# A change to a kernel

A Trainium2 kernel in raw Bass for eight cores. Each change is traced through the code before it is run; then its result is given, and at the end why.

## The inputs

From the reference program:

~~~python
D_MODEL = 1024
BATCH = 1
SEQ = 256
DEPTH = 2
CHUNK = 64
N_MIXERS = 2
EPS = 1e-6
NEG_INF = -1e30
SG_BLOCK = 128
SG_GROUPS = 8
SG_HALF = 3 * D_MODEL
SG_GROUP_DIM = SG_HALF // SG_GROUPS
ATT_HEADS = 16
ATT_KV_HEADS = 4
ATT_HEAD_DIM = 64
ATT_GROUP = ATT_HEADS // ATT_KV_HEADS
WINDOW = 128
W_CHUNKS = WINDOW // CHUNK
BAND = W_CHUNKS * CHUNK
REL_BUCKETS = 32
REL_MAX_DIST = 128
PEER_HEADS = 8
PEER_NKEYS = 128
PEER_EXPERTS = PEER_NKEYS * PEER_NKEYS
PEER_TOPK = 16
PEER_DK = 256
PEER_DK_HALF = PEER_DK // 2
PEER_TOKEN_BLOCK = 128
N_A_LAYERS = (DEPTH + 1) // 2
N_B_LAYERS = DEPTH // 2
kernel_name = "hybrid_gmlp_swa_sink_peer"
_drawn_inputs = setup_inputs
def setup_inputs(seed: int = 0) -> dict:
    key = jax.random.key(seed)
    ks = iter(jax.random.split(key, 32))
    def nrm(shape, scale):
        return jax.random.normal(next(ks), shape, jnp.float32) * scale
    D = D_MODEL
    qkv_w = (ATT_HEADS + 2 * ATT_KV_HEADS) * ATT_HEAD_DIM
    return {
        "x": nrm((BATCH, SEQ, D), 1.0),
        "rel_bias": nrm((REL_BUCKETS, ATT_HEADS), 0.5),
        "norm_mix_g": 1.0 + nrm((DEPTH, D), 0.02),
        "norm_ffn_g": 1.0 + nrm((DEPTH, D), 0.02),
        "norm_out_g": 1.0 + nrm((D,), 0.02),
        "sg_w_in": nrm((N_A_LAYERS, D, 2 * SG_HALF), D ** -0.5),
        "sg_b_in": nrm((N_A_LAYERS, 2 * SG_HALF), 0.02),
        "sg_ln_g": 1.0 + nrm((N_A_LAYERS, SG_HALF), 0.02),
        "sg_ln_b": nrm((N_A_LAYERS, SG_HALF), 0.02),
        "sg_w_s": nrm((N_A_LAYERS, SG_GROUPS, SG_BLOCK, SG_BLOCK), SG_BLOCK ** -0.5),
        "sg_b_s": 1.0 + nrm((N_A_LAYERS, SG_GROUPS, SG_BLOCK), 0.02),
        "sg_w_out": nrm((N_A_LAYERS, SG_HALF, D), SG_HALF ** -0.5),
        "sg_b_out": nrm((N_A_LAYERS, D), 0.02),
        "att_w_qkv": nrm((N_B_LAYERS, D, qkv_w), D ** -0.5),
        "att_b_qkv": nrm((N_B_LAYERS, qkv_w), 0.02),
        "att_sinks": nrm((N_B_LAYERS, ATT_HEADS), 0.5),
        "att_w_o": nrm((N_B_LAYERS, ATT_HEADS * ATT_HEAD_DIM, D), (ATT_HEADS * ATT_HEAD_DIM) ** -0.5),
        "att_b_o": nrm((N_B_LAYERS, D), 0.02),
        "peer_w_query": nrm((DEPTH, D, PEER_HEADS * PEER_DK), D ** -0.5),
        "peer_b_query": nrm((DEPTH, PEER_HEADS * PEER_DK), 0.02),
        "peer_sub_keys": nrm((DEPTH, PEER_HEADS, 2, PEER_NKEYS, PEER_DK_HALF), PEER_DK_HALF ** -0.5),
        "peer_u": nrm((DEPTH, PEER_EXPERTS, D), D ** -0.5),
        "peer_v": nrm((DEPTH, PEER_EXPERTS, D), PEER_TOPK ** -0.5),
    }
def setup_inputs(seed=0):
    import zlib
    import numpy as np
    out = dict(_drawn_inputs(seed))
    spreads = {}
    factors = {'norm_ffn_g': 7.975,
     'norm_out_g': 23.535,
     'sg_ln_g': 9.944,
     'sg_ln_b': 10.501,
     'sg_b_s': 8.764,
     'att_b_qkv': 17.845,
     'att_sinks': 23.055,
     'att_b_o': 15.491,
     'peer_b_query': 8.075,
     'sg_b_out': 4.469,
     'rel_bias': 4.946}
    for name, (base, spread) in spreads.items():
        noise = np.random.default_rng([zlib.crc32(name.encode()), seed]).standard_normal(out[name].shape)
        drawn = base * np.exp(spread * noise) if base else spread * noise
        out[name] = __import__('jax').numpy.asarray(drawn.astype(out[name].dtype))
    for name, factor in factors.items():
        out[name] = (out[name] * factor).astype(out[name].dtype)
    return out
~~~

## The kernel

This version passes the check below. Parts that the changes do not touch are left out, as marked.

~~~python
from contextlib import ExitStack
import concourse.bass as bass
from concourse import mybir
F32 = mybir.dt.float32
F32R = mybir.dt.float32r
U32 = mybir.dt.uint32
ACT = mybir.ActivationFunctionType
ALU = mybir.AluOpType
AX = mybir.AxisListType
CORES = 8
P = 128
D = 1024
T = 256
CHUNK = 64
OWN = CHUNK
COPIES = P // OWN
DC = D // P
# ... lines 18 to 34 left out
PEER_HEADS = 8
KEYS = 128
EXPERTS = KEYS * KEYS
TOPK = 16
# ... lines 39 to 78 left out
QUARTER = D // COPIES
SLOTS = [PEER_HEADS * TOPK, PEER_HEADS * TOPK // COPIES]
UNITS = [n // TOPK for n in SLOTS]
SLOT0 = [0, SLOTS[0]]
# ... lines 83 to 101 left out
N_WIN, N_EXT, N_FFN0, N_MIX1, N_FFN1, N_OUT = range(6)
class Count:
    def __init__(self, eng, sem):
        self.eng, self.sem, self.n = eng, sem, 0
    def add(self, ins):
        ins.then_inc(self.sem, 1)
        self.n += 1
    def wait(self, but=0):
        self.eng.wait_ge(self.sem, self.n - but)
# ... lines 111 to 113 left out
def build(nc, a, out):
    with ExitStack() as ctx:
        def sem(name):
            return ctx.enter_context(nc.semaphore(name))
# ... lines 118 to 140 left out
        KB = 1024
# ... lines 142 to 161 left out
        dot = take("dot", [P, SLOTS[0]])
        act_v = take("act_v", [P, SLOTS[0]])
# ... lines 164 to 166 left out
        rstd = take("rstd", [P, 6])
# ... lines 168 to 187 left out
        hT, kv_bias, out_bias_q, gain_q = within(
            h0, h0 + 11 * KB, ("hT", [P, DC, P], F32), ("kv_bias", [P, HALF], F32), ("out_bias_q", [P, QUARTER], F32),
            ("gain_q", [P, QUARTER], F32))
# ... lines 191 to 198 left out
        work, cand, rest, spare, top_v, top_i, cand_v, cand_i, cand_ij, idx_ab, copies, aq_bias = within(
            u0, u0 + 9 * KB, ("work", [P, 2, TOPK, TOPK], F32), ("cand", [P, TOPK * TOPK], F32),
            ("rest", [P, TOPK * TOPK], F32), ("spare", [P, 2, KEYS], F32), ("top_v", [P, 2, TOPK], F32),
            ("top_i", [P, 2, TOPK], U32), ("cand_v", [P, TOPK], F32), ("cand_i", [P, TOPK], U32),
            ("cand_ij", [P, 2, TOPK], U32), ("idx_ab", [P, 2, TOPK], F32), ("copies", [P, COPIES, P], F32),
            ("aq_bias", [P, QUARTER], F32))
        g0 = region(9 * KB)
        bias_bc, = within(g0, g0 + 9 * KB, ("bias_bc", [P, V_GROUPS - PRESET, HALF], F32))
        gb, = within(g0, g0 + 9 * KB, ("gb", [P, GB, 2, GROUP_DIM], F32))
        scores, q_sb, qT, mask = within(g0, g0 + 9 * KB, ("scores", [P, SCORED, 2, KEYS], F32), ("q_sb", [P, 2, HEAD_COLS], F32),
                                        ("qT", [P, 2, 2, P], F32), ("mask", [P, P], F32))
        e0 = region(UV * 8 * KB)
        e1 = cursor[0]
        w_hi, w_lo = within(e0 + 32 * KB, e1, ("w_hi", [P, RING, D], F32R), ("w_lo", [P, RING, D], F32R))
        uv, = within(e0, e1, ("uv", [P, UV, 2 * D], F32))
        u_sb, v_win, v_ext = within(e0, e0 + 32 * KB, ("u_sb", [P, SG], F32), ("v_win", [P, SG], F32),
                                    ("v_ext", [P, V_HALF], F32))
        x_ext, h_ext, bias_rows, xT, ext_rstd, ext_ssq = within(
            e0, e0 + 12 * KB, ("x_ext", [P, HALF], F32), ("h_ext", [P, HALF], F32),
            ("bias_rows", [P, HALF], F32), ("xT", [P, DC, P], F32),
            ("ext_rstd", [P, EXT], F32), ("ext_ssq", [P, 1], F32))
        tail, = within(e0 + 30 * KB, e0 + 32 * KB, ("tail", [P, HALF], F32))
        kv_sb, kT, aq_sb, aqT, probs, probsT = within(
            e0, e0 + 16 * KB, ("kv_sb", [P, HALF], F32), ("kT", [P, 2, P], F32), ("aq_sb", [P, AQ_COLS], F32),
            ("aqT", [P, PAIRS, P], F32), ("probs", [P, LOGITS, P], F32), ("probsT", [P, LOGITS, P], F32))
        attT, xq, xg = within(e1 - 8 * KB, e1, ("attT", [P, DC, OWN], F32), ("xq", [P, QUARTER], F32),
                              ("xg", [P, QUARTER], F32))
        top, neg_top, total, sink_e = (take(n, [P, LOGITS]) for n in ("top", "neg_top", "total", "sink_e"))
        assert cursor[0] <= nc.sbuf_usable_end, (cursor[0], nc.sbuf_usable_end)
        ps = ctx.enter_context(nc.psum_tensor("ps", [P, 8, HALF], F32))
        ACC = 6
        OWN_ACC = 1
        SUMS = 3
        def half_cut(half):
            return slice(half * HALF, (half + 1) * HALF)
        PIECE = QUARTER // 2
        WO_BANK = (OWN_ACC, 2)
        def piece_cut(piece):
            return slice(piece * PIECE, (piece + 1) * PIECE)
        own_hT = hT[:, 0:PAIRS, :].rearrange("p c (j t) -> p c j t", t=OWN)
        yq = h[:, half_cut(1)]
        idle, active = role[:, 0:1], role[:, 1:2]
        raw_in = [sem(f"raw_in{s}") for s in range(RAW)]
        uv_in = [sem(f"uv_in{s}") for s in range(UV)]
        gb_in = [sem(f"gb_in{s}") for s in range(GB)]
        last_u_in = [sem(f"last_u_in{s}") for s in range(SPLIT)]
        keys1_in = sem("keys1_in")
        tail_set = sem("tail_set")
# ... lines 247 to 252 stand in the diff
        gain1_in = sem("gain1_in")
        pair_at_in = sem("pair_at_in")
        pair_row_done = sem("pair_row_done")
        pair_in = [sem(f"pair_in{s}") for s in range(RAW // 2)]
        x_in = [sem("x_in_win"), sem("x_in_ext")]
        gain_cols_in, xT_done, ext_ssq_done, ext_diag_done, ext_sum_mm, bcast_mm = (
            sem(n) for n in ("gain_cols_in", "xT_done", "ext_ssq_done", "ext_diag_done", "ext_sum_mm", "bcast_mm"))
        (ident_in, token_sum_in, gain_in, bias_rows_in, const_in, ws_rows_in, ws_in, keys_in,
         att_bias_in, att_rows_in, y_out) = (
            sem(n) for n in (
            "ident_in", "token_sum_in", "gain_in", "bias_rows_in", "const_in", "ws_rows_in", "ws_in",
            "keys_in", "att_bias_in", "att_rows_in", "y_out"))
        (hi_done, lo_done, pe_done, consts_set, own_sum_r_done, bias_hi_done, bias_lo_done, ssq_done,
         ssum_done, std_done, rstd_done, h_done, tr_done, hT_hi_done, hT_lo_done, hT_ext_done, hT_done,
         v_gelu, u_gelu, ext_stats_done, swap_mm, v_var_done, v_std_done, v_rstd_done, v_hat_done,
         sv_done, us_done, usT_mm, usT_hi_done, usT_lo_done, x_added,
         diag_rstd_done, q_done, qT_mm, qT_done, score_mm, score_done, first_done, unit_done, gate_sub,
         exp_done, dot_done, gelu_done, diag_done, slot_done, half_done, mask_added, rstd_mm, k_mm,
         aq_done, k_done, v_done, aqT_mm, kT_mm, aqT_done, kT_done, logit_mm, neg_top_done, sink_sum,
         prob_exp, probs_done, probsT_mm, probsT_done, pv_mm, attT_done, xq_done, xg_done, xq_ssq_done, out_ssq_done, ssq_mm,
         own_mm, y_done, dve_seq) = (
            sem(n) for n in (
            "hi_done", "lo_done", "pe_done", "consts_set", "own_sum_r_done", "bias_hi_done",
            "bias_lo_done", "ssq_done", "ssum_done", "std_done", "rstd_done", "h_done", "tr_done",
            "hT_hi_done", "hT_lo_done", "hT_ext_done", "hT_done", "v_gelu", "u_gelu", "ext_stats_done",
            "swap_mm", "v_var_done", "v_std_done", "v_rstd_done", "v_hat_done", "sv_done", "us_done", "usT_mm", "usT_hi_done", "usT_lo_done", "x_added",
            "diag_rstd_done", "q_done", "qT_mm", "qT_done", "score_mm", "score_done", "first_done",
            "unit_done", "gate_sub", "exp_done", "dot_done", "gelu_done", "diag_done", "slot_done", "half_done",
            "mask_added", "rstd_mm", "k_mm", "aq_done", "k_done", "v_done", "aqT_mm",
            "kT_mm", "aqT_done", "kT_done", "logit_mm", "neg_top_done", "sink_sum", "prob_exp",
            "probs_done", "probsT_mm", "probsT_done", "pv_mm", "attT_done", "xq_done", "xg_done", "xq_ssq_done", "out_ssq_done",
            "ssq_mm", "own_mm", "y_done", "dve_seq"))
        def ext_rows(g):
            j = g // EXT_GROUPS
            return slice(j * EXT, (j + 1) * EXT)
        def mix_bank(i):
            return (4, 5, 0, 1)[i % 4]
        def slot_place(layer, s):
            n = SLOT0[layer] + s
            return n % UV, n // UV + 1
        HT_AFTER = {N_FFN0: HALVES, N_MIX1: 2 * HALVES, N_FFN1: 2 * HALVES + 2}
        def by_pieces(v, g):
            return v[:].rearrange("p (a c) -> p a c", a=2)[:, :, g * V_PIECE:(g + 1) * V_PIECE]
        def chunk_in(eng, n):
            if n < FIRST:
                eng.wait_ge(raw_in[n], DONE)
            else:
                eng.wait_ge(pair_in[n % RAW // 2], DONE * ((n - FIRST) // RAW + 1))
        block = ctx.enter_context(nc.Block())
        @block.sync
        def _(sp):
            def load_preset(g):
                sp.dma_start(bias_bc[:, g - PRESET, :], a["bias_rows"][ROW_V + g].partition_broadcast(P)).then_inc(
                    bias_bc_in[g - PRESET], DONE)
            sp.dma_start(x[:], a["x_win"]).then_inc(x_in[0], DONE)
            sp.dma_start(ident[:], a["ident"]).then_inc(ident_in, DONE)
            sp.dma_start(gain_cols[:], a["gain_cols"]).then_inc(gain_cols_in, DONE)
            for n in range(FIRST):
                if n == EXT_AT:
                    sp.dma_start(x_ext[:], a["x_ext"]).then_inc(x_in[1], DONE)
                if n == AHEAD:
                    sp.dma_start(pair_at[:], a["pair_at"]).then_inc(pair_at_in, DONE)
                    sp.dma_start(bias_rows[:], a["bias_rows"]).then_inc(bias_rows_in, DONE)
                    sp.dma_start(token_sum[:], a["token_sum"]).then_inc(token_sum_in, DONE)
                if n == PRESETS_AT:
                    load_preset(PRESET)
                sp.dma_start(raw[:, n, :], a["stream"][n]).then_inc(raw_in[n], DONE)
            for g in range(PRESET + 1, V_GROUPS):
                load_preset(g)
            sp.wait_ge(ssq_done, HALVES)
            for half in range(HALVES):
                sp.dma_start(h[:, half_cut(half)], a["bias_rows"][ROW_OUT + half].partition_broadcast(P)).then_inc(
                    out_bias_in, DONE)
            sp.wait_ge(hi_done, LOADS_AFTER)
            for to, name in ((iota, "iota"), (role, "role"), (sink, "sink"), (q_bias, "q_bias")):
                sp.dma_start(to[:], a[name]).then_inc(const_in, DONE)
            for to, name in ((ws, "ws"), (ws_ext, "ws_ext"), (bs, "bs")):
                sp.dma_start(to[:], a[name]).then_inc(ws_in, DONE)
            sp.wait_ge(tail_set, 1)
            sp.dma_start(ws_rows[:], a["ws_rows"]).then_inc(ws_rows_in, DONE)
            sp.dma_start(gain[:], a["ffn0"].partition_broadcast(P)).then_inc(gain_in, DONE)
            sp.wait_ge(bias_set, V_GROUPS - PRESET)
            for i, g in enumerate(GROUP_ORDER):
                if i >= GB:
                    sp.wait_ge(us_done, i - GB + 1)
                sp.dma_start(gb[:, i % GB, :, :].rearrange("p a c -> p (a c)"),
                             a["ln_gb"][g].partition_broadcast(P)).then_inc(gb_in[i % GB], DONE)
            sp.wait_ge(sv_done, SG_GROUPS)
            sp.dma_start(keys[:], a["keys"][0]).then_inc(keys_in, DONE)
            sp.wait_ge(x_added, HALVES)
            for to, name in ((copies, "copies"), (aq_bias, "aq_bias"), (out_bias_q, "out_bias_q"), (kv_bias, "kv_bias"),
                             (gain_q, "gain_q")):
                sp.dma_start(to[:], a[name]).then_inc(att_rows_in, DONE)
            for to, name in ((att_bias, "rel_bias"), (mask, "mask")):
                sp.dma_start(to[:], a[name]).then_inc(att_bias_in, DONE)
# ... lines 348 to 354 stand in the diff
        def _(pool):
            def gather_halves(layer):
                rows = a[f"experts{layer}"].rearrange("e (a d) -> (e a) d", a=2)
                slots = range(SLOTS[layer] - SPLIT, SLOTS[layer])
                def v_half(i):
                    n = SLOT0[layer] + slots[i]
                    pool.indirect_dma_start(uv[:, n % UV, D:2 * D], None, rows, bass.IndirectOffsetOnAxis(
                        expert_uv[:, i, 1:2], 0), bounds_check=2 * EXPERTS - 1, oob_is_err=False).then_inc(uv_in[n % UV], DONE)
                for i, s in enumerate(slots):
                    n = SLOT0[layer] + s
                    pool.wait_ge(slot_done, n - UV + 1)
                    pool.indirect_dma_start(uv[:, n % UV, 0:D], None, rows, bass.IndirectOffsetOnAxis(
                        expert_uv[:, i, 0:1], 0), bounds_check=2 * EXPERTS - 1, oob_is_err=False).then_inc(last_u_in[i], DONE)
                    if i:
                        v_half(i - 1)
                v_half(SPLIT - 1)
            def pair(k):
                n = FIRST + 2 * k
                held = n + 1 - RAW
                if AT_U <= held < SPLITS:
                    pool.wait_ge(lo_done, held + 1)
                elif held >= 0:
                    pool.wait_ge(pe_done, held + 1)
                pool.indirect_dma_start(raw[:, n % RAW:n % RAW + 2, :].rearrange("p a d -> p (a d)"), None, a["pairs"],
                                        bass.IndirectOffsetOnAxis(pair_row[:, k:k + 1], 0),
                                        bounds_check=PAIRS_IN * P - 1, oob_is_err=False).then_inc(
                    pair_in[n % RAW // 2], DONE)
            def gather(layer, s):
                n = SLOT0[layer] + s
                if s == 0:
                    pool.wait_ge(first_done, 2 * layer + 1)
                elif s == 1:
                    pool.wait_ge(first_done, 2 * layer + 2)
                elif s == TOPK // 2 or s % TOPK == 0:
                    pool.wait_ge(unit_done, UNIT0[layer] + s // TOPK + 1)
                if s >= UV:
                    pool.wait_ge(slot_done, n - UV + 1)
                elif layer == 1 and n % UV == UV - 1:
                    pool.wait_ge(own_mm, HALVES)
                pool.indirect_dma_start(uv[:, n % UV, :], None, a[f"experts{layer}"], bass.IndirectOffsetOnAxis(
                    expert[:, s:s + 1], 0), bounds_check=EXPERTS - 1, oob_is_err=False).then_inc(uv_in[n % UV], DONE)
            pool.memset(ones[:], 1.0).then_inc(consts_set, 1)
            pool.memset(eps[:], EPS).then_inc(consts_set, 1)
            pool.memset(tail[:], 0.0).then_inc(tail_set, 1)
            for n in range(FIRST, CLEAR_LATER):
                pool.memset(raw[:, n, :], 0.0).then_inc(pool_cleared, 1)
            pool.wait_ge(raw_in[0], DONE)
# ... lines 402 to 411 left out
            for s in range(SLOTS[0] - SPLIT):
                gather(0, s)
            gather_halves(0)
            for k in range(PAIRS_EARLY + 1, PAIRS_IN):
                pair(k)
                if k == PAIRS_EARLY + RAW // 2 - 1:
                    pool.wait_ge(dot_done, SLOTS[0])
                    pool.dma_start(gain[:, 0:QUARTER], a["ffn1_q"]).then_inc(gain1_in, DONE)
            for s in range(SLOTS[1] - SPLIT):
# ... lines 421 to 423 left out
        def _(act):
            def split_hi(n):
# ... lines 426 to 432 left out
                nc.scalar.activation(w_hi[:, n % RING, :], raw[:, n % RAW, :], ACT.Copy).then_inc(hi_done, 1)
# ... lines 434 to 438 left out
            def norm_root(k, n_sum):
                act.wait_ge(ssum_done, n_sum)
                nc.scalar.activation(std[:, k:k + 1], ssum[:, k:k + 1], ACT.Sqrt, scale=1.0 / D,
                                     bias=eps[:]).then_inc(std_done, 1)
            def evict_hT_hi(half):
                act.wait_ge(xT_done, half + 1)
                blocks = slice(half * HALF_BLOCKS, (half + 1) * HALF_BLOCKS)
                nc.scalar.activation(hT_hi[:, blocks, :], xT[:, blocks, :], ACT.Copy).then_inc(hT_hi_done, 1)
            def query_out(u):
# ... lines 448 to 450 left out
                nc.scalar.activation(q_sb[:, u % 2, 0:HEAD_COLS], ps[:, 2 + u % 2, 0:HEAD_COLS],
                                     ACT.Copy).then_inc(q_done, 1)
# ... lines 453 to 459 left out
            def query_scored(u):
# ... lines 461 to 463 left out
                nc.scalar.activation(scores[:, u % SCORED, :, :].rearrange("p m n -> p (m n)"),
                                     ps[:, u % 2, 0:2 * KEYS], ACT.Copy).then_inc(score_done, 1)
# ... lines 466 to 470 left out
            def experts(layer):
                for s in range(SLOTS[layer]):
# ... lines 473 to 504 left out
            nc.scalar.activation(bias_hl[:], bias_rows[:], ACT.Copy).then_inc(bias_hi_done, 1)
# ... lines 506 to 512 left out
            def preset_v(g):
# ... lines 514 to 516 left out
                nc.scalar.activation(ps[:, bank, :], bias_bc[:, g - PRESET, :], ACT.Copy)
                for j in range(2):
                    rows = slice(j * EXT, (j + 1) * EXT)
                    ins = nc.scalar.activation(ps[rows, bank + 1, 0:V_PIECE],
                                               bias_bc[rows, g - PRESET, j * V_PIECE:(j + 1) * V_PIECE], ACT.Copy)
                ins.then_inc(bias_set, 1)
            def evict_usT(g):
# ... lines 524 to 526 left out
                nc.scalar.activation(usT_hi[:, g % 2, :, :].rearrange("p k t -> p (k t)"),
                                     ps[:, 2 + g % 2, 0:GROUP_DIM], ACT.Copy).then_inc(usT_hi_done, 1)
# ... lines 529 to 531 left out
            for i in range(PER_GROUP * V_GROUPS):
                split_hi(AT_V + i + AHEAD)
                if i == PER_GROUP - 1:
                    act.wait_ge(ext_sum_mm, 1)
                    nc.scalar.activation(ext_rstd[:], ps[:, 3, P:P + EXT], ACT.Sqrt, scale=1.0 / D,
# ... lines 537 to 542 left out
            for i in range(PER_GROUP * V_GROUPS):
# ... lines 544 to 555 left out
                if i == 11:
                    act.wait_ge(v_rstd_done, 1)
                    nc.scalar.activation(v_ext[:], v_ext[:], ACT.Identity, scale=v_rstd[:, 1:2],
# ... lines 559 to 580 left out
            nc.scalar.activation(aqT[:].rearrange("p i t -> p (i t)"), ps[:, 7, 0:AQ_COLS], ACT.Copy).then_inc(
                aqT_done, 1)
            act.wait_ge(kT_mm, 1)
            nc.scalar.activation(kT[:].rearrange("p i k -> p (i k)"), ps[:, 6, 0:2 * P], ACT.Copy).then_inc(kT_done, 1)
            for e in range(2):
                act.wait_ge(neg_top_done, e + 1)
                for i in range(PAIRS):
                    j = e * PAIRS + i
                    nc.scalar.activation(probs[:, j, :], ps[:, 2 + e, i * P:(i + 1) * P], ACT.Exp,
                                         bias=neg_top[:, j:j + 1], accum_out=total[:, j:j + 1]).then_inc(prob_exp, 1)
                act.wait_ge(sink_sum, e + 1)
                some = slice(e * PAIRS, (e + 1) * PAIRS)
                nc.scalar.activation(sink_e[:, some], sink_e[:, some], ACT.Exp).then_inc(prob_exp, 1)
            for e in range(2):
                act.wait_ge(probsT_mm, e + 1)
                nc.scalar.activation(probsT[:, e * PAIRS:(e + 1) * PAIRS, :].rearrange("p j t -> p (j t)"),
                                     ps[:, (4, 6)[e], :], ACT.Copy).then_inc(probsT_done, 1)
            act.wait_ge(pv_mm, 1)
            nc.scalar.activation(attT[:, 0:4, :].rearrange("p m t -> p (m t)"), ps[:, 5, 0:4 * OWN],
                                 ACT.Copy).then_inc(attT_done, 1)
            nc.scalar.preload_act_table(ACT.Sqrt)
            act.wait_ge(xq_done, 2)
            nc.scalar.activation(aq_sb[:], xq[:], ACT.Square, accum_out=ssq[:, N_FFN1, 0:1]).then_inc(xq_ssq_done, 1)
            act.wait_ge(ssq_mm, 1)
            nc.scalar.activation(std[:, N_FFN1:N_FFN1 + 1], ps[:, SUMS, 0:1], ACT.Sqrt, scale=1.0 / D,
                                 bias=eps[:]).then_inc(std_done, 1)
            def own_query_out(u):
                act.wait_ge(pe_done, AT_Q[1] + OWN_CHUNKS * (u + 1))
                if u >= 2:
                    act.wait_ge(qT_mm, PEER_HEADS + u - 1)
                nc.scalar.activation(q_sb[:, u % 2, :], ps[:, (5, 0)[u % 2], 0:HEAD_COLS], ACT.Copy).then_inc(q_done, 1)
            def own_query_scored(u):
                act.wait_ge(score_mm, PEER_HEADS + u + 1)
                nc.scalar.activation(scores[:, u, :, :].rearrange("p m n -> p (m n)"), ps[:, 2, u % 2 * 2 * KEYS:(u % 2 + 1) * 2 * KEYS],
                                     ACT.Copy).then_inc(score_done, 1)
            def own_h(half):
                act.wait_ge(own_mm, half + 1)
                nc.scalar.activation(h[:, half_cut(half)], ps[:, ACC + half, :], ACT.Copy,
                                     scale=rstd[:, N_FFN1:N_FFN1 + 1]).then_inc(h_done, 1)
            own_query_out(0)
            nc.scalar.preload_act_table(ACT.Exp)
            act.wait_ge(rstd_done, N_FFN1 + 1)
            for half in range(HALVES):
                own_h(half)
            own_query_out(1)
            own_query_scored(1)
            gate_exp(1, 0)
            experts(1)
            nc.scalar.preload_act_table(ACT.Sqrt)
            act.wait_ge(slot_done, sum(SLOTS))
            nc.scalar.activation(h[:, half_cut(0)], ps[:, OWN_ACC, 0:QUARTER], ACT.Square,
                                 accum_out=ssq[:, N_OUT, 0:1]).then_inc(out_ssq_done, 1)
# ... lines 633 to 638 stand in the diff
            def split_lo(n):
                if n >= SPLITS:
                    return
                dve.wait_ge(hi_done, n + 1)
                nc.vector.tensor_tensor(w_lo[:, n % RING, :], raw[:, n % RAW, :], w_hi[:, n % RING, :].bitcast(F32),
                                        ALU.subtract).then_inc(lo_done, 1)
            def norm_rstd(k, n_sum):
                if n_sum:
                    dve.wait_ge(ssq_done, HALVES * n_sum)
                    nc.vector.tensor_tensor(ssum[:, k:k + 1], ssq[:, k, 0:1], ssq[:, k, 1:2],
                                            ALU.add).then_inc(ssum_done, 1)
                dve.wait_ge(std_done, k + 1)
                nc.vector.reciprocal(rstd[:, k:k + 1], std[:, k:k + 1]).then_inc(rstd_done, 1)
                dve.wait_ge(rstd_done, k + 1)
            def xT_gain(half):
                dve.wait_ge(tr_done, half + 1)
                blocks = slice(half * HALF_BLOCKS, (half + 1) * HALF_BLOCKS)
                seq.add(nc.vector.tensor_tensor(
                    xT[:, blocks, :], ps[:, half, :].rearrange("p (c t) -> p c t", t=P),
                    gain_cols[:, 0, blocks].unsqueeze(2).broadcast_to([P, HALF_BLOCKS, P]), ALU.mult))
            def evict_hT_lo(half):
                dve.wait_ge(hT_hi_done, half + 1)
                blocks = slice(half * HALF_BLOCKS, (half + 1) * HALF_BLOCKS)
                nc.vector.tensor_tensor(hT_lo[:, blocks, :], xT[:, blocks, :], hT_hi[:, blocks, :].bitcast(F32),
                                        ALU.subtract).then_inc(hT_lo_done, 1)
            def scale_xT(half):
                blocks = slice(half * HALF_BLOCKS, (half + 1) * HALF_BLOCKS)
                nc.vector.tensor_tensor(
                    xT[:, blocks, :], xT[:, blocks, :],
                    ps[:, 3, 0:P].unsqueeze(1).broadcast_to([P, HALF_BLOCKS, P]), ALU.mult).then_inc(xT_done, 1)
            def evict_hT(k, n_tr, half):
                dve.wait_ge(tr_done, n_tr + half)
                blocks = slice(half * HALF_BLOCKS, (half + 1) * HALF_BLOCKS)
                nc.vector.tensor_tensor(
                    hT[:, blocks, :], ps[:, half, :].rearrange("p (c t) -> p c t", t=P),
                    gain_cols[:, k - N_FFN0 + 1, blocks].unsqueeze(2).broadcast_to([P, HALF_BLOCKS, P]),
                    ALU.mult).then_inc(hT_done, 1)
            def add_and_turn(n_half, whole, n_whole, k, n_tr):
                for half in range(HALVES):
                    if half == 0:
                        dve.wait_ge(half_done, n_half)
                    else:
                        dve.wait_ge(whole, n_whole)
                    cut = half_cut(half)
                    nc.vector.tensor_tensor(x[:, cut], x[:, cut], ps[:, ACC + half, :], ALU.add).then_inc(x_added, 1)
                    evict_hT(k, n_tr, half)
            def rstd_on_diagonal(k):
                nc.vector.tensor_scalar(rstd_diag[:], ident[:], rstd[:, k:k + 1], None, ALU.mult).then_inc(
# ... lines 687 to 693 left out
            def find_indices(k0, k1, among=TOPK):
# ... lines 695 to 700 left out
                seq.add(nc.vector.tensor_tensor(to, to, top_i[:, :, 0:among].unsqueeze(2).broadcast_to(shape), ALU.mult))
            def find_experts(u, k0, k1, among=TOPK):
# ... lines 703 to 705 left out
                return nc.vector.scalar_tensor_tensor(expert[:, u * TOPK + k0:u * TOPK + k1], idx_ab[:, 0, k0:k1],
                                                      float(KEYS), idx_ab[:, 1, k0:k1], ALU.mult, ALU.add)
            def unit_part(layer, u, part):
# ... lines 709 to 713 left out
                if part == 0:
# ... lines 715 to 723 left out
                    if known:
                        seq.wait()
                        seq.link(nc.vector.scalar_tensor_tensor(idx_ab[:, 0, 0:1], top_i[:, 0, 0:1], float(KEYS),
                                                                top_i[:, 1, 0:1], ALU.mult, ALU.add))
# ... lines 728 to 766 left out
                else:
                    seq.link(find_experts(u, 8 if known else 0, TOPK))
                    nc.vector.scalar_tensor_tensor(
                        expert_uv[:], expert[:, SLOTS[layer] - SPLIT:SLOTS[layer]].unsqueeze(2).broadcast_to([P, SPLIT, 2]),
                        2.0, iota[:, 0:2].unsqueeze(1).broadcast_to([P, SPLIT, 2]), ALU.mult, ALU.add).then_inc(unit_done, 1)
            def unit_gate(layer, u):
# ... lines 773 to 775 left out
                seq.link(nc.vector.tensor_scalar(part, part, gate_sum[:, u:u + 1], active, ALU.mult, ALU.mult))
            def experts(layer):
# ... lines 778 to 780 left out
                for s in range(SLOTS[layer]):
                    r, lap = slot_place(layer, s)
                    if s >= SLOTS[layer] - SPLIT:
                        dve.wait_ge(last_u_in[s - SLOTS[layer] + SPLIT], DONE * (layer + 1))
# ... lines 785 to 788 left out
                    nc.vector.tensor_tensor_reduce(gain[:], uv[:, r, 0:D], h[:], 1.0, 0.0, ALU.mult, ALU.add,
# ... lines 790 to 805 left out
                    if s0 + s >= DIAGS:
                        dve.wait_ge(slot_done, s0 + s - DIAGS + 1)
                    nc.vector.tensor_scalar(diag[:, (s0 + s) % DIAGS, 0:cols], spread, act_v[:, s:s + 1],
                                            gate[:, s:s + 1], ALU.mult, ALU.mult).then_inc(diag_done, 1)
            dve.wait_ge(x_in[0], DONE)
            nc.vector.tensor_tensor_reduce(h[:, half_cut(1)], x[:, half_cut(1)], x[:, half_cut(1)], 1.0, 0.0, ALU.mult,
# ... lines 812 to 831 left out
            nc.vector.tensor_scalar(diag[:, 0, :], ident[:], ext_ssq[:], None, ALU.mult).then_inc(ext_diag_done, 1)
# ... lines 833 to 839 left out
            def turn_ext():
                dve.wait_ge(std_done, N_EXT + 1)
                nc.vector.reciprocal(ext_rstd[:], ext_rstd[:]).then_inc(rstd_done, 1)
                dve.wait_ge(rstd_done, N_EXT + 1)
                dve.wait_ge(tr_done, HALVES + 1)
                for c in range(DC):
                    at_col = c % HALF_BLOCKS * P + c // HALF_BLOCKS * EXT
                    ins = nc.vector.scalar_tensor_tensor(hT_ext[:, c, :], ps[:, 2, at_col:at_col + EXT],
                                                         gain_cols[:, 0, c:c + 1], ext_rstd[:], ALU.mult, ALU.mult)
# ... lines 849 to 866 left out
            def gate_u(i):
# ... lines 868 to 874 left out
                seq.link(nc.vector.tensor_tensor(to, ps[:, mix_bank(i), 0:GROUP_DIM], gb[:, i % GB, 0, :], ALU.mult))
                seq.link(nc.vector.scalar_tensor_tensor(to, gb[:, i % GB, 1, :], row_sum[:, g:g + 1], to, ALU.mult,
                                                        ALU.add))
                nc.vector.scalar_tensor_tensor(to, to, bs[:, g:g + 1], u_sb[:, g * GROUP_DIM:(g + 1) * GROUP_DIM],
                                               ALU.add, ALU.mult).then_inc(us_done, 1)
# ... lines 880 to 886 left out
            for i in range(PER_GROUP * V_GROUPS):
# ... lines 888 to 893 left out
                if i == 4:
# ... lines 895 to 899 left out
                    seq.add(nc.vector.tensor_scalar(ext_mean, ext_mean, 0.5, None, ALU.mult))
                    seq.link(nc.vector.scalar_tensor_tensor(ext_gap[:], ext_gap[:], 0.25, ext_gap[:], ALU.mult,
                                                            ALU.mult))
                    nc.vector.scalar_tensor_tensor(v_var[:, 1:2], ext_sum[:, 1:2], 0.5, ext_gap[:], ALU.mult,
                                                   ALU.add).then_inc(v_var_done, 1)
                if i == 8:
                    dve.wait_ge(v_std_done, 1)
                    seq.link(nc.vector.reciprocal(v_rstd[:], v_std[:]))
                    nc.vector.scalar_tensor_tensor(ext_shift[:], ext_mean, -1.0, v_rstd[:, 1:2], ALU.mult,
                                                   ALU.mult).then_inc(v_rstd_done, 1)
                if i == 9:
                    nc.vector.tensor_scalar(v_win[:], v_win[:], win_mean, v_rstd[:, 0:1], ALU.subtract,
                                            ALU.mult).then_inc(v_hat_done, 1)
# ... lines 913 to 932 left out
            def normed(half):
                nc.vector.scalar_tensor_tensor(h[:, half_cut(half)], x[:, half_cut(half)], rstd[:, N_FFN0:N_FFN0 + 1],
                                               gain[:, half_cut(half)], ALU.mult, ALU.mult).then_inc(h_done, 1)
# ... lines 936 to 940 left out
            for m in range(2):
                nc.vector.tensor_tensor(qT[:, 0, m, :], ps[:, 4, m * P:(m + 1) * P], rstd_row[:], ALU.mult).then_inc(
# ... lines 943 to 947 left out
            add_and_turn(2, slot_done, SLOTS[0], N_MIX1, 6)
            norm_rstd(N_MIX1, 3)
            dve.wait_ge(att_rows_in, ATT_ROWS * DONE)
            seq.add(nc.vector.tensor_scalar(aq_bias[:], aq_bias[:], HEAD_DIM ** -0.5, None, ALU.mult))
            dve.wait_ge(rstd_mm, 1)
            seq.link(nc.vector.tensor_scalar(rstd_own[:], ps[:, 6, 2 * P:2 * P + 1], HEAD_DIM ** -0.5, None, ALU.mult))
            nc.vector.scalar_tensor_tensor(aq_sb[:], ps[:, 5, 0:QUARTER], rstd_own[:], aq_bias[:], ALU.mult,
# ... lines 955 to 957 left out
            nc.vector.scalar_tensor_tensor(kv_sb[:, k_cut], ps[:, 4, 0:HALF // 2], rstd[:, N_MIX1:N_MIX1 + 1],
                                           kv_bias[:, k_cut], ALU.mult, ALU.add).then_inc(k_done, 1)
            halves_of = [slice(e * PAIRS, (e + 1) * PAIRS) for e in range(2)]
            for e, some in enumerate(halves_of):
# ... lines 962 to 964 left out
                seq.link(nc.vector.tensor_tensor(top[:, some], top[:, some], sink[:, some], ALU.max))
                nc.vector.tensor_scalar(neg_top[:, some], top[:, some], -1.0, None, ALU.mult).then_inc(neg_top_done, 1)
                nc.vector.tensor_tensor(sink_e[:, some], sink[:, some], top[:, some], ALU.subtract).then_inc(sink_sum, 1)
            dve.wait_ge(pe_done, AT_WO)
            nc.vector.scalar_tensor_tensor(kv_sb[:, v_cut], ps[:, 0, 0:HALF // 2], rstd[:, N_MIX1:N_MIX1 + 1],
                                           kv_bias[:, v_cut], ALU.mult, ALU.add).then_inc(v_done, 1)
            for e, some in enumerate(halves_of):
                dve.wait_ge(prob_exp, (PAIRS + 1) * (e + 1))
                seq.link(nc.vector.tensor_tensor(total[:, some], total[:, some], sink_e[:, some], ALU.add))
                seq.link(nc.vector.reciprocal(total[:, some], total[:, some]))
                for j in range(e * PAIRS, (e + 1) * PAIRS):
                    nc.vector.tensor_scalar(probs[:, j, :], probs[:, j, :], total[:, j:j + 1], None, ALU.mult).then_inc(
                        probs_done, 1)
            dve.wait_ge(pv_mm, 1)
            nc.vector.tensor_copy(attT[:, 4:8, :].rearrange("p m t -> p (m t)"), ps[:, 7, 0:4 * OWN]).then_inc(
                attT_done, 1)
            for piece in range(2):
                if piece == 0:
                    dve.wait_ge(first_piece_mm, 1)
                else:
                    dve.wait_ge(pe_done, AT_Q[1])
                cut = piece_cut(piece)
                nc.vector.tensor_tensor(xq[:, cut], ps[:, WO_BANK[piece], 0:PIECE], out_bias_q[:, cut], ALU.add).then_inc(
                    xq_done, 1)
                dve.wait_ge(tr_done, 8 + piece)
                blocks = slice(piece * PAIRS // 2, (piece + 1) * PAIRS // 2)
                nc.vector.tensor_tensor(
                    own_hT[:, blocks], ps[:, (0, 3)[piece], 0:PIECE].rearrange("p (c j t) -> p c j t", c=PAIRS // 2, t=OWN),
                    gain_cols[:, N_FFN1 - N_FFN0 + 1, :].rearrange("p (j c) -> p c j", c=PAIRS)[:, blocks].unsqueeze(
                        3).broadcast_to([P, PAIRS // 2, COPIES, OWN]), ALU.mult).then_inc(hT_done, 1)
            dve.wait_ge(gain1_in, DONE)
            nc.vector.tensor_tensor(xg[:], xq[:], gain[:, 0:QUARTER], ALU.mult).then_inc(xg_done, 1)
            norm_rstd(N_FFN1, 0)
            rstd_on_diagonal(N_FFN1)
            def own_query_turned(u):
                dve.wait_ge(qT_mm, PEER_HEADS + u + 1)
                if u >= 2:
                    dve.wait_ge(score_mm, PEER_HEADS + u - 1)
                nc.vector.tensor_tensor(
                    qT[:, u % 2, :, :].rearrange("p m (g t) -> p m g t", t=OWN),
                    ps[:, (4, 3)[u % 2], 0:2 * P].rearrange("p (m g t) -> p m g t", m=2, t=OWN),
                    q_bias[:, 1, :].rearrange("p (g u m) -> p u m g", u=UNITS[1], m=2)[:, u].unsqueeze(3).broadcast_to(
                        [P, 2, COPIES, OWN]), ALU.add).then_inc(qT_done, 1)
            own_query_turned(0)
            for part in range(UNIT_PARTS):
                unit_part(1, 0, part)
# ... lines 1011 to 1019 stand in the diff
                nc.tensor.matmul(to, l_hi, r_hi, start=start, stop=False, skip_group_check=True)
                nc.tensor.matmul(to, l_hi, r_lo, start=False, stop=False, skip_group_check=True)
                return nc.tensor.matmul(to, l_lo, r_hi, start=False, stop=stop, skip_group_check=True)
            def keep_busy(times):
                for _ in range(times):
                    nc.tensor.matmul(ps[:, 6, 0:QUARTER], ones[:].broadcast_to([P, P]), ones[:].broadcast_to([P, QUARTER]),
                                     start=True, stop=True, skip_group_check=True)
            def add_bias(to, row, start=False, stop=True):
                select = own_sum_r[:, row:row + 1].broadcast_to([P, P])
                return nc.tensor.matmul(to, select, bias_hl[:], start=start, stop=stop, skip_group_check=True)
            def win_products(n, q, bank):
                pe.wait_ge(lo_done, n + 1)
                for i in range(2):
                    c = 2 * q + i
                    mm = three(ps[:, bank, :], hT_hi[:, c, :], hT_lo[:, c, :], w_hi[:, n % RING, half_cut(i)],
                               w_lo[:, n % RING, half_cut(i)], c == 0 and n < PRESET * PER_GROUP,
                               False)
                mm.then_inc(win_done, 1)
            def ext_cut(j, i=0):
                return slice(i * HALF + j * V_PIECE, i * HALF + (j + 1) * V_PIECE)
            def ext_to(j, bank):
                return ps[j * EXT:(j + 1) * EXT, bank, 0:V_PIECE]
            def ext_products(n, q, bank):
                for i in range(2):
                    c = 2 * q + i
                    for j in range(2):
                        mm = nc.tensor.matmul(ext_to(j, bank), hT_ext[:, c, :], raw[:, n % RAW, ext_cut(j, i)],
                                              start=c == 0 and n < PRESET * PER_GROUP,
                                              stop=False, skip_group_check=True)
                return mm
            def ext_bias(g, bank):
                select = ident[:, ROW_V + g:ROW_V + g + 1].broadcast_to([P, EXT])
                for j in range(2):
                    mm = nc.tensor.matmul(ext_to(j, bank), select, bias_rows[:, ext_cut(j)], start=False,
                                          stop=False, skip_group_check=True)
                return mm
            def transposes(of, done, n_done, half):
                pe.wait_ge(done, n_done + half + 1)
                for i in range(HALF_BLOCKS):
                    c = half * HALF_BLOCKS + i
                    mm = nc.tensor.transpose(ps[:, half, i * P:(i + 1) * P], of[:, c * P:(c + 1) * P], ident[:])
                mm.then_inc(tr_done, 1)
            def quarters(n, bank, l, start, stop):
                chunk_in(pe, n)
                for j in range(COPIES):
                    mm = nc.tensor.matmul(ps[j * OWN:(j + 1) * OWN, bank, 0:QUARTER], l,
                                          raw[:, n % RAW, j * QUARTER:(j + 1) * QUARTER], start=start, stop=stop,
# ... lines 1067 to 1124 left out
            def query1():
# ... lines 1126 to 1166 left out
                def whole(half):
                    pe.wait_ge(xg_done, 1)
                    nc.tensor.matmul(ps[:, ACC + half, :], copies[:, half, :], xg[:], start=True,
# ... lines 1170 to 1175 left out
                nc.tensor.matmul(ps[:, OWN_ACC, 0:QUARTER], ident[:], xq[:], start=True, stop=False, skip_group_check=True)
# ... lines 1177 to 1182 left out
            def experts(layer):
                s0 = SLOT0[layer]
                for s in range(SLOTS[layer]):
                    r, lap = slot_place(layer, s)
                    if s >= SLOTS[layer] - SPLIT:
                        pe.wait_ge(uv_in[r], DONE * lap)
                    pe.wait_ge(diag_done, s0 + s + 1)
                    at_diag, last = (s0 + s) % DIAGS, s == SLOTS[layer] - 1
# ... lines 1191 to 1196 left out
                    else:
                        for j in range(COPIES):
                            mm = nc.tensor.matmul(ps[j * OWN:(j + 1) * OWN, OWN_ACC, 0:QUARTER], diag[:, at_diag, 0:OWN],
                                                  uv[:, r, D + j * QUARTER:D + (j + 1) * QUARTER], start=False, stop=last,
                                                  skip_group_check=True)
                    mm.then_inc(slot_done, 1)
# ... lines 1203 to 1217 left out
                    elif SLOTS[1] - WARM_END <= s < SLOTS[1] - SPLIT:
                        keep_busy(1 + (s == SLOTS[1] - SPLIT - 1))
# ... lines 1220 to 1377 left out
            pe.wait_ge(rstd_done, N_MIX1 + 1)
            pe.wait_ge(att_rows_in, ATT_ROWS * DONE)
            nc.tensor.matmul(ps[:, 6, 2 * P:2 * P + 1], copies[:, 0, :], rstd[:, N_MIX1:N_MIX1 + 1], start=True,
# ... lines 1381 to 1413 left out
            def residual(piece):
                for j in range(COPIES):
                    at_col = j * QUARTER + piece * PIECE
# ... lines 1417 to 1444 left out
            for piece in range(2):
                for m in range(DC):
                    n = AT_WO + m
                    chunk_in(pe, n)
                    for j in range(COPIES):
                        at_col = j * QUARTER + piece * PIECE
# ... lines 1451 to 1462 left out
            pe.wait_ge(out_ssq_done, 1)
            nc.tensor.matmul(ps[:, SUMS, 0:1], token_sum[:], ssq[:, N_OUT, 0:1], start=True, stop=True,
# ... lines 1465 to 1481 left out
def kernel(**inputs):
# ... lines 1483 to 1505 left out
    everyone = {
# ... lines 1507 to 1510 left out
        "aq_bias": np.repeat(b_qkv[:D][q_order].reshape(COPIES, QUARTER), OWN, axis=0),
        "gain_q": np.repeat(w["norm_out_g"].reshape(COPIES, QUARTER), OWN, axis=0),
        "ffn1_q": np.repeat(w["norm_ffn_g"][1].reshape(COPIES, QUARTER), OWN, axis=0),
        "out_bias_q": np.repeat(w["att_b_o"][0].reshape(COPIES, QUARTER), OWN, axis=0),
# ... lines 1515 to 1535 left out
    for core in range(CORES):
        c, own, before, twin = window(core)
# ... lines 1538 to 1574 left out
    out = nc.dram_tensor("y", (P, QUARTER), F32, kind="ExternalOutput").ap()
    build(nc, aps, out)
    r = run_bass_kernel_spmd(nc, maps, core_ids=list(range(CORES)))
    return np.concatenate([r.results[core]["y"].reshape(COPIES, OWN, QUARTER).transpose(1, 0, 2).reshape(OWN, D)
                           for core in range(0, CORES, 2)], axis=0).reshape(1, T, D)
~~~

## The check

Each version is built for the chip and then run in the instruction-level simulator with its race detector on. The run must end, and the outputs must be finite and agree with the reference within bounds. A version can fail by a data race, a semaphore race, a deadlock, NaN or inf, wrong values, a read of memory that it has not written, or a refusal by the build. The simulator fills memory that was never written with NaN and refuses most reads of bytes that still belong to an earlier tile.

## Change 1, to the kernel above

~~~diff
--- before.py
+++ after.py
@@ -247,6 +247,7 @@
         win_done = sem("win_done")
         pool_cleared = sem("pool_cleared")
         out_bias_in = sem("out_bias_in")
+        y_scaled = sem("y_scaled")
         bias_bc_in = [sem(f"bias_bc_in{g}") for g in range(PRESET, V_GROUPS)]
         bias_set = sem("bias_set")
         first_piece_mm = sem("first_piece_mm")
@@ -348,7 +349,7 @@
             sp.wait_ge(score_mm, PEER_HEADS)
             sp.wait_ge(pe_done, AT_WO)
             sp.dma_start(keys[:], a["keys"][1]).then_inc(keys1_in, DONE)
-            sp.wait_ge(y_done, 1)
+            sp.wait_ge(y_done, 2)
             sp.dma_start(out, yq).then_inc(y_out, DONE)
             sp.wait_ge(y_out, DONE)
         @block.gpsimd
@@ -633,6 +634,10 @@
             act.wait_ge(ssq_mm, 2)
             nc.scalar.activation(std[:, N_OUT:N_OUT + 1], ps[:, SUMS, 0:1], ACT.Sqrt, scale=1.0 / D,
                                  bias=eps[:]).then_inc(std_done, 1)
+            act.wait_ge(y_scaled, 1)
+            act.wait_ge(rstd_done, N_OUT + 1)
+            nc.scalar.activation(yq[:, piece_cut(1)], xg[:, piece_cut(1)], ACT.Copy,
+                                 scale=rstd[:, N_OUT:N_OUT + 1]).then_inc(y_done, 1)
         @block.vector
         def _(dve):
             seq = Count(dve, dve_seq)
@@ -1011,9 +1016,12 @@
             own_query_turned(1)
             dve.wait_ge(h_done, 2 * HALVES)
             experts(1)
+            dve.wait_ge(slot_done, sum(SLOTS))
+            nc.vector.tensor_tensor(xg[:], ps[:, OWN_ACC, 0:QUARTER], gain_q[:], ALU.mult).then_inc(y_scaled, 1)
             norm_rstd(N_OUT, 0)
-            nc.vector.scalar_tensor_tensor(yq, ps[:, OWN_ACC, 0:QUARTER], rstd[:, N_OUT:N_OUT + 1], gain_q[:], ALU.mult,
-                                           ALU.mult).then_inc(y_done, 1)
+            dve.wait_ge(y_scaled, 1)
+            nc.vector.tensor_scalar(yq[:, piece_cut(0)], xg[:, piece_cut(0)], rstd[:, N_OUT:N_OUT + 1], None,
+                                    ALU.mult).then_inc(y_done, 1)
         @block.tensor
         def _(pe):
             def three(to, l_hi, l_lo, r_hi, r_lo, start, stop):
~~~

### Trace

1. The diff, hunk by hunk.
 - Declarations: a new semaphore `y_scaled`.
 - Sync: the wait before `sp.dma_start(out, yq)` goes from `y_done` 1 to 2.
 - Scalar tail: after the final Sqrt it waits for `y_scaled` 1 and `rstd_done` `N_OUT + 1` = 6. It then does a Copy of `xg[:, piece_cut(1)]` scaled by `rstd[:, 5:6]` into `yq[:, piece_cut(1)]`, adding 1 to `y_done`.
 - Vector tail: a wait for `slot_done` `sum(SLOTS)`, then a `tensor_tensor` of `ps[:, OWN_ACC, 0:QUARTER]` and `gain_q` into `xg`, incrementing `y_scaled`. `norm_rstd(N_OUT, 0)` follows, then a wait for `y_scaled`, then a `tensor_scalar` into `yq[:, piece_cut(0)]`. The old `scalar_tensor_tensor` from PSUM is gone.

2. Shapes. `P` = 128 and `OWN` = 64 give `COPIES` = 2 and `QUARTER` = 512. `PIECE` = 256, so the pieces are columns 0:256 and 256:512. `yq` is `h[:, 512:1024]`, so the pieces write h columns 512:768 and 768:1024. They are disjoint and together cover the stored [128, 512]. `xg` is also [128, 512]. The shapes agree.

3. Does the store wait for both halves? `y_done` is raised once by Vector and once by Scalar. No other printed increment of it remains. Value 2 needs both, in either order, and `sp.wait_ge(y_done, 2)` waits for exactly that. No partial count can satisfy the wait.

4. Can the tail deadlock? Scalar waits for `slot_done` 192 (128 + 64), does the Square and raises `out_ssq_done`. The tensor engine waits for that, sums into bank `SUMS` = 3, and Scalar waits for `ssq_mm` 2 and raises `std_done`. Vector waits for `slot_done` 192, raises `y_scaled`, then waits for `std_done` 6 and raises `rstd_done` 6. Scalar's new waits come after its Sqrt on its queue, so it has already issued what Vector needs. Vector's part needs nothing from Scalar's new instruction. There is no cycle.

5. Does `xg` still hold somebody's bytes? `attT` takes 8*64*4 = 2048 bytes, `xq` 2048 and `xg` 2048, placed in the last 8 KiB of the `uv` region. A `uv` slot is 2*1024*4 = 8192 bytes, so `xg` lies in slot `UV - 1`, at byte 4096 of it, which is the first 512 columns of the v half. In layer 1 that slot is filled with expert rows. Could a gather or a matmul still touch it when Vector writes `xg`? The last matmul increments `slot_done` to 192, and the Trainium skill (TensorE) states that matmuls complete in program order, so every `uv` read is over. The gathers had landed before those matmuls consumed them: the last slots by the printed `pe.wait_ge(uv_in[r], DONE * lap)`. For the earlier slots the Vector-side waiting lines are partly left out, but this wait must exist for the products already computed. The write follows those reads.

6. What of the older readers of `xg`? `whole(half)` reads it by matmul for `own_mm`. Scalar's `own_h` waits for `own_mm` before raising `h_done`, and Vector waits for `h_done` `2 * HALVES` before `experts(1)`. That also orders the new write. The new readers of `xg` both wait for `y_scaled` 1, Vector included, so the same-engine read is covered by a semaphore as well. The bytes are written under the name `xg` before either read.

7. Writes into `yq`: the expert dots read all of `h`. Their results feed `act_v`, the diagonals and then `slot_done` 192, so those reads are over. Scalar's Square writes h columns 0:512, disjoint from `yq`. Closed by `half_cut(0)`.

8. Operand rules. The new `tensor_tensor` has one PSUM input and one SBUF input, and the skill allows Vector one PSUM tensor input. The output is fp32 in SBUF. `rstd` as a [P, 1] scale on a Copy has the same form as in `own_h`. `gain_q` is loaded through `att_rows_in`, which Vector waited for at `dve.wait_ge(att_rows_in, ATT_ROWS * DONE)`. `rstd[:, 5:6]` is awaited at 6 on both engines.

9. Now bank 1. Who reads `ps[:, OWN_ACC, ...]` after the last expert? Scalar:
 `act.wait_ge(slot_done, sum(SLOTS))`
 `nc.scalar.activation(h[:, half_cut(0)], ps[:, OWN_ACC, 0:QUARTER], ACT.Square, ...)`
 Vector, new:
 `dve.wait_ge(slot_done, sum(SLOTS))`
 `nc.vector.tensor_tensor(xg[:], ps[:, OWN_ACC, 0:QUARTER], gain_q[:], ALU.mult)`
 Both cover 128 partitions and 512 fp32 columns: all of bank 1 in all four quadrants.

10. Does anything order these two? Scalar's Square raises `out_ssq_done`, which only the tensor engine is seen to await. Vector first learns of the Square through `std_done` 6, inside `norm_rstd(N_OUT, 0)`, which stands after the new read. In the other direction Scalar waits for `y_scaled` only after its Square and Sqrt. Neither read waits for the other. Both are released by the same increment, `slot_done` = 192.

11. Is the overlap real in time? By the skill's times, a Scalar pass over 512 elements takes several hundred ns (0.833 ns each plus the fixed part), and a Vector fp32 `tensor_tensor` of 512 takes about 691 ns. With both started at the same semaphore value, they overlap. Before the change, Vector read the bank only after `norm_rstd`, i.e. after `std_done` 6, which follows `out_ssq_done`, so the Square had finished. That order came from the removed `scalar_tensor_tensor`'s position, and the new instruction has none.

12. Does it matter that both are reads? The Trainium skill (PSUM) says that Scalar-read with Vector-read on one bank and quadrant raises `PSUM_COLLISION`, and that the colliding readers mostly get wrong data. It calls for ordering by bank and quadrant. Plain memory-race logic would not object to two reads, so the result depends on the check treating bank conflicts as races, and its list of failures fits that.

13. Other places. `ps[:, SUMS, 0:1]` in bank 3 is written by the tensor engine and read by Scalar after `ssq_mm` 2, and Vector does not touch it there. The Vector `tensor_scalar` and Scalar Copy at the end are both SBUF only, on disjoint outputs. One added semaphore changes no buffer space.

14. Weighing. The counts, aliasing and operands all close, and arithmetic stays gain times sum times rstd, merely in another order. The one open fault is in steps 9 to 12: Scalar and Vector read bank 1 with nothing between them, released together. The forecast is a race reported as a PSUM bank conflict. The remaining chance of a pass rests on two reads being tolerated.

Verdict before the run: it fails with a data race (chance of passing: 24 in 100).

### Result

The version failed with a data race.

~~~text
PsumBankConflict: PSUM bank conflict (core 0): Activation READ(ps) and the earlier DVE READ(ps) both use PSUM bank 1, partitions 0-31, and nothing orders them: the earlier instruction is DVE instruction #1127 and engine Activation is only synchronized with DVE instructions through #1126.
Prior Instruction I-4322 : DVE TensorTensor wait:S[slot_done]>=192 out=[dt.float32@xg_144_set:[[512, 128], [1, 512]]] in=[dt.float32@ps_set+512:[[4096, 128], [1, 512]], dt.float32@gain_q_97_set:[[512, 128], [1, 512]]] op=AluOpType.mult  update:S[y_scaled]++1
Current Instruction I-2119 : ACT Activation wait:S[slot_done]>=192 out=[dt.float32@h_sb_51_set:[[1024, 128], [1, 512]], dt.float32@ssq_70_set+10:[[12, 128], [1, 1]]] in=[dt.float32@ps_set+512:[[4096, 128], [1, 512]], 0, 1, 0] func=ActivationFunctionType.Square  update:S[out_ssq_done]++1
~~~

## Trying a fix

Steps 9 to 12 found it: prior I-4322 is Vector's DVE #1127, current I-2119 is Scalar's Square, both waiting only for slot_done 192 to read bank 1. Scalar knows Vector only through #1126. Vector must wait for out_ssq_done 1, which the Square raises.

~~~diff
--- before.py
+++ after.py
@@ -1018,4 +1018,5 @@
             experts(1)
             dve.wait_ge(slot_done, sum(SLOTS))
+            dve.wait_ge(out_ssq_done, 1)
             nc.vector.tensor_tensor(xg[:], ps[:, OWN_ACC, 0:QUARTER], gain_q[:], ALU.mult).then_inc(y_scaled, 1)
             norm_rstd(N_OUT, 0)
~~~

The Square completes before it raises out_ssq_done, so Vector's read of bank 1 follows it. Scalar waits for y_scaled only after its Square and Sqrt, so no cycle arises. The printed code shows one increment of out_ssq_done, and the tensor engine awaits the same count of 1. No space or increment changes. Two engines still raise y_done, but its wait needs both. A hidden fault in the left-out lines is the small remaining risk. Chance of passing: 93 in 100.

The patched version passed the check.

The pass confirms that the added wait orders the two reads of bank 1 and shows no second fault; the patched version was not run on a chip. The patch cures the fault. The product into `xg` can no longer overlap the Square, but it still comes before `norm_rstd(N_OUT, 0)`, and the final scaling stays split between Vector and Scalar. By the printed code the opposite order, with the Square waiting for `y_scaled` 1, would also separate the two reads, since Vector raises `y_scaled` without waiting for the Square; it was not tried. The kept `slot_done` wait is now redundant, since the Square itself follows that count. The printed code shows no other place to mend.

## Why change 1 failed

The deciding rule, that two engines may not be on one bank and quadrant at once even when both read, comes from the PSUM skill page. Before the change, Vector's read stood after `norm_rstd`, whose `std_done` wait follows the Square. The fault is real on a chip too, with status 1004 and mostly wrong data where the two reads overlap in time. This kernel was not run on one.

The trace in hindsight. The forecast of a race was right, and steps 9 and 10, which hold, decided it. Step 12's doubt, whether the checker objects to two reads, is settled by the message, which names a read on each side.

Step 5 rested on a left-out wait for the earlier `uv` slots, and the patched version passed without a complaint there. Step 11's overlap in time was estimated from skill timings; the message reports missing order, not measured overlap.

To carry over. When a PSUM read is moved ahead of the chain that used to precede it, list every other engine's access to the same bank and quadrant, reads included, and find an order between it and the moved read, by one semaphore or a chain of them; a shared wait on the same producer gives none.
